# A change to a kernel

A Trainium2 kernel in raw Bass. Each change is traced through the code before it is run; then its result is given, and at the end why.

## The inputs

From the reference program:

~~~python
D_MODEL = 1024
BATCH = 1
SEQ = 512
DEPTH = 2
N_EVEN = (DEPTH + 1) // 2
N_ODD = DEPTH // 2
MIX_WIDTH = D_MODEL
HALF = MIX_WIDTH // 2
ML_HEADS = 4
ML_HD = HALF // ML_HEADS
ML_CHUNK = 64
FOX_HEADS = 8
FOX_HD = HALF // FOX_HEADS
FOX_QBLOCK = 128
SSM_HEADDIM = 64
SSM_HEADS = HALF // SSM_HEADDIM
SSM_GROUPS = 2
SSM_HPG = SSM_HEADS // SSM_GROUPS
SSM_STATE = 128
SSM_CONV = 4
SSM_CHUNK = 128
SSM_CONV_CH = HALF + 2 * SSM_GROUPS * SSM_STATE
POOL_WINDOWS = (2, 4, 8, 16)
POOL_GROUPS = 4
POOL_GW = HALF // POOL_GROUPS
D_FF = 256 * ((8 * D_MODEL // 3 + 255) // 256)
FFN_CONV = 3
EVEN_IN = 4 * HALF + 2 * ML_HEADS + 3 * HALF + FOX_HEADS
ODD_IN = HALF + SSM_CONV_CH + SSM_HEADS + HALF
LN_EPS = 1e-5
ALPHA = (2.0 * DEPTH) ** 0.25
BETA = (8.0 * DEPTH) ** -0.25
DEPTH_2 = 1
GDN_HEADS = 8
GDN_DK = 128
GDN_DV = 128
GDN_CONV = 4
GDN_CHUNK = 64
DSA_HEADS = 8
DSA_KV_HEADS = 2
DSA_DH = 128
IDX_HEADS = 8
IDX_DIM = 64
TOPK_MAX = 256
Q_BLOCK = 128
D_FF_2 = 2816
def setup_inputs(seed=0):
    out = dict(first_inputs(seed))
    for name, value in second_inputs(seed + 1).items():
        if name != "x":
            out[name + "_2"] = value
    return out
def setup_inputs(seed=0):
    import zlib
    import numpy as np
    out = dict(_drawn_inputs(seed))
    spreads = {}
    factors = {'ev_ml_norm': 8.0,
     'od_conv_b': 5.307,
     'od_d_skip': 7.016,
     'od_ssm_norm': 6.774,
     'od_pool_b': 6.859,
     'ffn_conv_b': 4.346,
     'norm1_g_2': 3.493,
     'gdn_norm_g_2': 7.94,
     'idx_k_norm_g_2': 6.529,
     'branch_gate_b_2': 8.0,
     'norm2_g_2': 11.831,
     'ffn_conv_b_2': 11.519,
     'final_g_2': 8.267}
    for name, (base, spread) in spreads.items():
        noise = np.random.default_rng([zlib.crc32(name.encode()), seed]).standard_normal(out[name].shape)
        drawn = base * np.exp(spread * noise) if base else spread * noise
        out[name] = __import__('jax').numpy.asarray(drawn.astype(out[name].dtype))
    for name, factor in factors.items():
        out[name] = (out[name] * factor).astype(out[name].dtype)
    return out
~~~

## The kernel

This version passes the check below. Parts that the changes do not touch are left out, as marked.

~~~python
from contextlib import ExitStack
import numpy as np
import concourse.bass as bass
from concourse import mybir
ALU = mybir.AluOpType
ACT = mybir.ActivationFunctionType
F32 = mybir.dt.float32
BF16 = mybir.dt.bfloat16
F32R = mybir.dt.float32r
AX_X = mybir.AxisListType.X
P = 128
SEQ = 512
TILES = SEQ // P
DM = 1024
# ... lines 15 to 21 left out
RMS_EPS = 1e-6
# ... lines 23 to 25 left out
SLOTS = 6
# ... lines 27 to 31 left out
BLOCK = 32
XBC_AT = (0, 1, 2, 3, 4, 6, 5, 7)
# ... lines 34 to 61 left out
K_ID, K_MT, K_MQ, K_CNT, K_SEL = 0, P, 2 * P, 3 * P, 3 * P + 64
# ... lines 63 to 67 left out
    def next(self, *key):
        self.n += 1
        if key:
            self.marks[key] = self.n
        return 1
    def mark(self, *key):
        self.marks[key] = self.n
    def find(self, *key):
        return self.marks.get(key, 1)
def build_program(nc, stream, params, brow, poolw, consts, xt, xn, gains, out, marks):
    with ExitStack() as ctx:
# ... lines 79 to 82 left out
        arena = sb("arena", [P, 62, SEQ])
        with nc.sbuf_tensor("ring", [P, SLOTS, 8 * P], F32) as ring:
            pass
        wlo = sb("wlo", [P, SLOTS, 8 * P], F32R)
        whi = sb("whi", [P, SLOTS, 8 * P], F32R)
# ... lines 88 to 90 left out
        xhi, xlo = xs[:, 0:8, :], xs[:, 8:16, :]
# ... lines 92 to 97 left out
        inv128 = sb("inv128", [P, P])
        small = sb("small", [P, 256])
        pw = sb("pw", [P, TILES, P])
        bank = [ctx.enter_context(nc.psum_tensor(f"bank{b}", [P, SEQ], F32)) for b in range(8)]
        ident = con[:, K_ID:K_ID + P]
# ... lines 103 to 109 left out
        U, MIX = arena[:, 8:16, :], arena[:, 16:24, :]
# ... lines 111 to 120 left out
        tensor_out, scalar_out, vector_out, gpsimd_out = sem("tensor_out"), sem("scalar_out"), sem("vector_out"), sem("gpsimd_out")
        tensor_at, scalar_at, vector_at, gpsimd_at = (Counts(marks.setdefault(n, {})) for n in ("tensor", "scalar", "vector", "gpsimd"))
        SCALAR, VECTOR = (scalar_out, scalar_at), (vector_out, vector_at)
# ... lines 124 to 132 left out
        def _(sp):
# ... lines 134 to 144 left out
            for u in range(SLOTS, UNITS):
# ... lines 146 to 148 left out
                if u in gains_at:
                    n, semaphore, at, key = gains_at[u]
# ... lines 151 to 179 left out
        gq, gk, gv = arena[:, 24:32, :], arena[:, 32:40, :], arena[:, 40:48, :]
        gqkv_at = [8 + j if j < 8 else j - 8 if j < 16 else j for j in range(24)]
        z2 = arena[:, 8:16, :]
        def heads(block):
            return block.rearrange("p (h n) -> p h n", h=4)
# ... lines 185 to 192 left out
        gdn_work = []
        for g in range(2):
            G = dict(zip(("gam", "eg", "kb"), (heads(arena[:, 48 + 3 * g + i, :]) for i in range(3))))
            G |= dict(zip(("at", "u", "kbg", "kd", "vb", "qq"), (heads(scratch[:, 8 * g + i, :]) for i in range(6))))
            pairs = scratch[:, 8 * g + 6:8 * g + 8, :].rearrange("p a n -> p (a n)")
            G["pairs"] = pairs
# ... lines 199 to 212 stand in the diff
            if name == "mo":
                return bank[7]
# ... lines 215 to 221 left out
        def tile(b):
            return bank[b][:, :].rearrange("p (h n) -> p h n", h=4)
# ... lines 224 to 239 left out
        floor, square, scale = ([arena[:, 56 + 3 * g + i, :] for g in range(2)] for i in range(3))
# ... lines 241 to 282 left out
        def _(pe):
            reader = {}
            def claim(b):
                if b in reader:
                    (semaphore, at), key = reader[b]
                    pe.wait_ge(semaphore, at.find(*key))
            def unit_split(u):
                pe.wait_ge(wlo_done, u + 1)
            def products(out, wcols, xs3, first, last):
                (ah, al), (bh, bl) = wcols, xs3
                nc.tensor.matmul(out, ah, bh, start=first, stop=False)
                nc.tensor.matmul(out, ah, bl, start=False, stop=False)
                return nc.tensor.matmul(out, al, bh, start=False, stop=last)
# ... lines 296 to 312 left out
            def run_moving(name, n):
                kk = 8 * P // n
# ... lines 315 to 326 left out
            def piece(name, j, k):
                u, b = FIRST[name] + j, int(bank_of(name, j).name[4:])
                if k == 0:
                    claim(b)
                    unit_split(u)
                w = slice(k * P, (k + 1) * P)
                m = products(bank[b][:], (whi[:, u % SLOTS, w], wlo[:, u % SLOTS, w]), (xhi[:, k, :], xlo[:, k, :]), k == 0, k == DC - 1)
                if k == DC - 1:
                    m.then_inc(units_done, 1)
# ... lines 336 to 342 stand in the diff
                    if j not in waited:
                        waited.add(j)
                        unit_split(u0 + j)
                    if (j, tt) not in waited:
                        waited.add((j, tt))
                        ready(j, tt)
                    b, s, t, w = 2 * tt + half, (u0 + j) % SLOTS, slice(tt * P, (tt + 1) * P), slice(half * SEQ, (half + 1) * SEQ)
# ... lines 350 to 357 stand in the diff
                for j in range(head):
                    for tt in tiles[0]:
                        for half in (0, 1):
                            part(j, tt, half)
                for j in range(head):
                    for tt in tiles[1]:
# ... lines 364 to 725 left out
            if True:
                def four(b, l, r, rows=P, n=P):
                    for hh in range(4):
                        m = nc.tensor.matmul(tile(b)[0:rows, hh, 0:n], l(hh), r(hh), start=True, stop=True)
                    return m
# ... lines 731 to 735 left out
                def early_gates(i):
                    c, g = divmod(i, 2)
                    cs = slice(c * P, (c + 1) * P)
# ... lines 739 to 744 left out
                def early_scores(i):
                    c, g = divmod(i, 2)
                    cs = slice(c * P, (c + 1) * P)
# ... lines 748 to 761 left out
                def within_unit(j):
                    if 18 <= j < 22:
                        early_scores(2 * (j - 18))
# ... lines 765 to 770 stand in the diff
                        claim(b)
# ... lines 772 to 829 stand in the diff
                            pe.wait_ge(gpsimd_out, gpsimd_at.find("kbg", t))
# ... lines 831 to 836 stand in the diff
                        if c:
                            pe.wait_ge(vector_out, vector_at.find("r", t))
                        else:
# ... lines 840 to 848 stand in the diff
                            if c:
                                m = nc.tensor.matmul(tile(b + 1)[:, hh, :], state[:, g, hh, :], G["eg"][:, hh, :], start=False, stop=True)
                        m.then_inc(tensor_out, tensor_at.next("o", t))
                        reader[b + 1] = (VECTOR, ("og", t))
                        if c < TILES - 1:
                            claim(b + 2)
# ... lines 855 to 867 stand in the diff
        def _(act):
            A = nc.scalar.activation
            split = [0]
            def split_units(end):
                for v in range(split[0], min(end, UNITS - 1) + 1):
                    act.wait_ge(ring_sem[v % SLOTS], 16 * (v // SLOTS + 1))
                    A(whi[:, v % SLOTS, :], ring[:, v % SLOTS, :], ACT.Copy).then_inc(whi_done, 1)
                split[0] = max(split[0], end + 1)
# ... lines 876 to 878 left out
            def split_operand(name, src, ready=None):
                for k in range(DC):
                    if ready is not None:
                        act.wait_ge(vector_out, vector_at.find(*ready, k))
# ... lines 883 to 889 stand in the diff
                    else:
                        act.wait_ge(vector_out, vector_at.find("mixed", (tt, g)))
                A(xhi[:, :, cs], MIX[:, :, cs], ACT.Copy).then_inc(scalar_out, scalar_at.next("xh", "mix2", tt))
            def evac(name, func, dst, bias=0.0, scale=1.0, wait=None):
                for j in range(COUNT[name]):
# ... lines 895 to 897 left out
                    b = bias(j) if callable(bias) else bias
# ... lines 899 to 903 left out
            def double_norm():
                end = FIRST["down1"] + COUNT["down1"]
                def inverse_root(dst, src, eps, scale, name, tt):
                    A(dst, src, ACT.Ln, bias=epsilon(eps), scale=scale).then_inc(scalar_out, scalar_at.next())
                    act.wait_ge(scalar_out, scalar_at.n)
                    A(dst, dst, ACT.Exp, scale=-0.5).then_inc(scalar_out, scalar_at.next("root", name, tt))
# ... lines 910 to 912 left out
                def mean_square(tt):
                    act.wait_ge(vector_out, vector_at.find("layered", tt))
                    A(XN[:, tt, :], XT[:, tt, :], ACT.Square, accum_out=stats(tt, 14, 15)).then_inc(scalar_out, scalar_at.next())
                    act.wait_ge(scalar_out, scalar_at.n)
                    inverse_root(stats(tt, 15, 16), stats(tt, 14, 15), RMS_EPS, 1.0 / DM, "rms1", tt)
                    if tt < 2:
                        act.wait_ge(scalar_out, scalar_at.n)
                        A(XN[:, tt, :], XT[:, tt, :], ACT.Copy, scale=stats(tt, 15, 16)).then_inc(scalar_out, scalar_at.next("normed", "rms1", tt))
                def turned(tt, g):
                    act.wait_ge(tensor_out, tensor_at.find("turned", "rms1", tt, g))
                    for c in range(4 * g, 4 * g + 4):
                        src, cs = bank[2 * tt + g][:, (c % 4) * P:(c % 4 + 1) * P], slice(tt * P, (tt + 1) * P)
# ... lines 925 to 949 left out
            def token_norm(name, nxt, eps, gain, bias=None):
                split_units(FIRST[name] + COUNT[name] + 1)
                source = 14 if bias is None else 13
                def root(tt):
                    act.wait_ge(vector_out, vector_at.find("variance", nxt, tt))
                    A(stats(tt, 15, 16), stats(tt, source, source + 1), ACT.Sqrt, bias=epsilon(eps)).then_inc(scalar_out, scalar_at.next("root", nxt, tt))
                def turned(tt, g):
                    act.wait_ge(tensor_out, tensor_at.find("turned", nxt, tt, g))
                    for c in range(4 * g, 4 * g + 4):
                        A(U[:, c, tt * P:(tt + 1) * P], bank[2 * tt + g][:, (c % 4) * P:(c % 4 + 1) * P], ACT.Identity, scale=col(gain, c),
                          bias=0.0 if bias is None else col(bias, c)).then_inc(scalar_out, scalar_at.next("x32", nxt, tt, g))
# ... lines 961 to 1251 left out
            if True:
# ... lines 1253 to 1258 left out
                for j in range(24):
# ... lines 1260 to 1262 left out
                    if 1 <= j <= 16:
                        done = arena[:, 24 + gqkv_at[j - 1], :]
# ... lines 1265 to 1290 left out
                for j in range(DC):
                    unit_done("gatea", j)
                    act.wait_ge(vector_out, vector_at.find("adiag", 7))
                    if j >= 2:
                        act.wait_ge(vector_out, vector_at.find("gated", j - 2))
                    A(gate_high[:, j % 2, :], bank_of("gatea", j)[:], ACT.Tanh, bias=small[:, 216 + j:217 + j], scale=0.5).then_inc(scalar_out, scalar_at.next("read", "gatea", j))
                    A(z2[:, j, :], z2[:, j, :], ACT.Silu).then_inc(scalar_out, scalar_at.next("z2", j))
                    act.wait_ge(vector_out, vector_at.find("read", "gqkv", 16 + j))
                    A(gv[:, j, :], gv[:, j, :], ACT.Silu).then_inc(scalar_out, scalar_at.next("gqkv", 16 + j))
                act.preload_act_table_set("natural_log_exp_and_others")
# ... lines 1301 to 1306 stand in the diff
                        act.wait_ge(tensor_out, tensor_at.find("gb", t))
                        decay(G["gam"], b, c, g, "gam", t)
                        act.wait_ge(tensor_out, tensor_at.find("ge", t))
                        A(G["eg"], tile(b + 2), ACT.Exp).then_inc(scalar_out, scalar_at.next("eg", t))
                    elif part == 1:
                        act.wait_ge(tensor_out, tensor_at.find("vt", t))
                        for hh in range(4):
# ... lines 1314 to 1345 stand in the diff
                scalar_at.mark("stage", "rms2")
            ffn(2)
            token_norm("down2", "rmsf", RMS_EPS, None)
        @block.gpsimd
        def _(pool):
            nc.gpsimd.memset(inv128[:], 1.0 / P).then_inc(gpsimd_out, gpsimd_at.next())
            nc.gpsimd.memset(ones[:], 1.0).then_inc(gpsimd_out, gpsimd_at.next())
            nc.gpsimd.memset(small[:, 250:251], LN_EPS).then_inc(gpsimd_out, gpsimd_at.next())
            nc.gpsimd.memset(small[:, 251:252], RMS_EPS).then_inc(gpsimd_out, gpsimd_at.next())
# ... lines 1355 to 1389 left out
            for c, g, part in gdn_order:
                t, G = (c, g), gdn_work[g]
                if part == 0:
                    m = slice(c * 8 + 4 * g, c * 8 + 4 * g + 4)
                    pool.wait_ge(gpsimd_out, gpsimd_at.n)
                    if c:
                        pool.wait_ge(tensor_out, tensor_at.find("vn", (c - 1, g)))
                    for b in range(4):
                        q = slice(b * BLOCK, (b + 1) * BLOCK)
                        nc.gpsimd.tensor_copy(G["u"][q, :, q], upper_diag[q, m, :]).then_inc(gpsimd_out, gpsimd_at.next())
# ... lines 1400 to 1417 stand in the diff
        def _(dve):
            V = nc.vector
            STT = nc.vector.scalar_tensor_tensor
            split = [0]
            def split_units(end):
                for v in range(split[0], min(end, UNITS - 1) + 1):
                    dve.wait_ge(whi_done, v + 1)
                    V.tensor_tensor(wlo[:, v % SLOTS, :], ring[:, v % SLOTS, :], whi[:, v % SLOTS, :], ALU.subtract).then_inc(wlo_done, 1)
                split[0] = max(split[0], end + 1)
# ... lines 1427 to 1434 left out
                    V.tensor_tensor(xlo[:, k, :], src[:, k, :], xhi[:, k, :], ALU.subtract).then_inc(vector_out, vector_at.next("xl", name, k))
# ... lines 1436 to 1438 left out
                V.tensor_tensor(xlo[:, c, t], U[:, c, t], xhi[:, c, t], ALU.subtract).then_inc(vector_out, vector_at.next("xl", name, tt, g))
# ... lines 1440 to 1446 left out
            def mean_square(tt, *key):
                dve.wait_ge(vector_out, vector_at.n)
                STT(stats(tt, 14, 15), stats(tt, 12, 13), stats(tt, 12, 13), stats(tt, 13, 14), ALU.mult, ALU.add).then_inc(vector_out, vector_at.next(*key))
            def inverse_root(name, tt, c=15):
                dve.wait_ge(scalar_out, scalar_at.find("root", name, tt))
                V.reciprocal(stats(tt, c, c + 1), stats(tt, c, c + 1)).then_inc(vector_out, vector_at.next())
                dve.wait_ge(vector_out, vector_at.n)
# ... lines 1454 to 1511 left out
                def scaled(tt):
                    dve.wait_ge(scalar_out, scalar_at.find("root", "rms1", tt))
                    dve.wait_ge(vector_out, vector_at.find("layered", tt))
                    V.tensor_scalar(XN[:, tt, :], XT[:, tt, :], stats(tt, 15, 16), None, ALU.mult).then_inc(vector_out, vector_at.next("normed", "rms1", tt))
# ... lines 1516 to 1618 left out
                V.tensor_tensor(xlo[:, k, :], MIX[:, k, :], xhi[:, k, :], ALU.subtract).then_inc(vector_out, vector_at.next("xl", "mix0", k))
# ... lines 1620 to 1663 left out
                V.tensor_tensor(xlo[:, k, :], MIX[:, k, :] if k < 4 else pool_out[k - 4], xhi[:, k, :], ALU.subtract).then_inc(vector_out, vector_at.next("xl", "mix1", k))
# ... lines 1665 to 1721 left out
                V.tensor_tensor(xlo[:, k, :], U[:, k, :], xhi[:, k, :], ALU.subtract).then_inc(vector_out, vector_at.next("xl", "x", k))
# ... lines 1723 to 1938 left out
            if True:
# ... lines 1940 to 1949 left out
                for j in range(24):
# ... lines 1951 to 1960 left out
                    at = gqkv_at[j]
# ... lines 1962 to 1990 left out
                for j in range(DC):
# ... lines 1992 to 1998 left out
                    dve.wait_ge(scalar_out, scalar_at.find("z2", j))
                    STT(z2[:, j, :], gate_high[:, j % 2, :], 1.0, z2[:, j, :], ALU.add, ALU.mult).then_inc(vector_out, vector_at.next("gated", j))
                def gate_columns(x, c, g):
# ... lines 2002 to 2048 stand in the diff
                                if c:
# ... lines 2050 to 2068 stand in the diff
            ffn(2)
            token_norm("down2", "rmsf", 1.0, "final", lambda: dve.wait_ge(gb_sem, 16 * 5))
def lay_out(inp):
    f = {k: np.asarray(v) for k, v in inp.items()}
    units = []
    def stationary(w, padded=None):
        k, n = w.shape
        for j in range(n // P):
            units.append(w[:, j * P:(j + 1) * P].reshape(DC, P, P).transpose(1, 0, 2).reshape(P, 8 * P))
# ... lines 2078 to 2084 left out
        for x, part in enumerate(parts):
# ... lines 2086 to 2109 left out
    for at in XBC_AT:
# ... lines 2111 to 2162 left out
        for part in (0, 32, 64):
# ... lines 2164 to 2171 left out
def kernel(**inputs):
# ... lines 2173 to 2176 left out
    for _ in range(2):
        nc = _bacc.Bacc("TRN2", target_bir_lowering=False, num_devices=1, dynamic_dma_scratch_size=1024)
        args = [nc.dram_tensor(k, v.shape, F32, kind="ExternalInput").ap() for k, v in arrays.items()]
        args.append(nc.dram_tensor("out", (SEQ, DM), F32, kind="ExternalOutput").ap())
# ... lines 2181 to 2184 left out
~~~

## The check

Each version is built for the chip and then run in the instruction-level simulator with its race detector on. The run must end, and the outputs must be finite and agree with the reference within bounds. A version can fail by a data race, a semaphore race, a deadlock, NaN or inf, wrong values, a read of memory that it has not written, or a refusal by the build. The simulator fills memory that was never written with NaN and refuses most reads of bytes that still belong to an earlier tile.

## Change 1, to the kernel above

~~~diff
--- before.py
+++ after.py
@@ -199,14 +199,22 @@
             G["t6"], G["x5"], G["x6"], G["t5"] = (pairs[:, 256 * i:256 * (i + 1)].rearrange("p (h n) -> p h n", h=4) for i in range(4))
             gdn_work.append(G)
         state = arena[:, 58:60, :].rearrange("p g (h n) -> p g h n", h=4)
-        HALF_STEP, STEPS = 5, 10
+        LAG, STEPS = 4, 9
         out2_splits = {(0, 1): FIRST["out2"] + 3, (1, 0): FIRST["out2"] + 4, (1, 1): FIRST["out2"] + 5}
         gdn_order = []
-        for n in range(STEPS * TILES + HALF_STEP):
+        for n in range(STEPS * TILES + LAG):
             if n < STEPS * TILES:
                 gdn_order.append((n // STEPS, 0, n % STEPS))
-            if n >= HALF_STEP:
-                gdn_order.append(((n - HALF_STEP) // STEPS, 1, (n - HALF_STEP) % STEPS))
+            if n >= LAG:
+                gdn_order.append(((n - LAG) // STEPS, 1, (n - LAG) % STEPS))
+        def head_squares(c, g):
+            return gdn_work[g]["kd" if c < TILES - 1 else "gam"]
+        def roots(c, g):
+            return gdn_work[g]["kd" if c < TILES - 1 else "kb"]
+        def query_squares(c, g):
+            return gdn_work[g]["qq"] if c < TILES - 1 else heads(arena[:, 56 + g, :])
+        def outputs(c, g):
+            return gq[:, 4 * g:4 * g + 4, c * P:(c + 1) * P]
         def bank_of(name, j):
             if name in ("fq", "fk"):
                 return bank[4 + j % 2]
@@ -336,7 +344,7 @@
                     reader[b] = (VECTOR if name == "fq" else SCALAR, ("read", name, j))
             def token_parts(name, slot, ready):
                 n, u0 = COUNT[name], FIRST[name]
-                waited, claimed, done = set(), set(), {}
+                waited, claimed, begun, done = set(), set(), set(), {}
                 def part(j, tt, half):
                     if (j, tt, half) in done:
                         return done[j, tt, half]
@@ -350,8 +358,23 @@
                     if b not in claimed:
                         claimed.add(b)
                         claim(b)
-                    done[j, tt, half] = products(bank[b][:], (xhi[:, slot(j), t], xlo[:, slot(j), t]), (whi[:, s, w], wlo[:, s, w]), j == 0, j == n - 1)
+                    if (j, tt, half) in begun:
+                        done[j, tt, half] = nc.tensor.matmul(bank[b][:], xlo[:, slot(j), t], whi[:, s, w], start=False, stop=j == n - 1)
+                    else:
+                        done[j, tt, half] = products(bank[b][:], (xhi[:, slot(j), t], xlo[:, slot(j), t]), (whi[:, s, w], wlo[:, s, w]), j == 0, j == n - 1)
                     return done[j, tt, half]
+                def high(j, tt, half):
+                    if j not in waited:
+                        waited.add(j)
+                        unit_split(u0 + j)
+                    b, s, t, w = 2 * tt + half, (u0 + j) % SLOTS, slice(tt * P, (tt + 1) * P), slice(half * SEQ, (half + 1) * SEQ)
+                    if b not in claimed:
+                        claimed.add(b)
+                        claim(b)
+                    begun.add((j, tt, half))
+                    nc.tensor.matmul(bank[b][:], xhi[:, slot(j), t], whi[:, s, w], start=j == 0, stop=False)
+                    nc.tensor.matmul(bank[b][:], xhi[:, slot(j), t], wlo[:, s, w], start=False, stop=False)
+                part.high = high
                 return part
             def token_products(name, part, nxt, head=2, tiles=((2, 3, 0), (1,))):
                 n, tail = COUNT[name], COUNT[name] - TAIL
@@ -765,6 +788,12 @@
                         early_scores(2 * (j - 18) + 1)
                 run_units("gqkv", VECTOR, after=after_unit, middle=within_unit)
                 run_units("gatea", SCALAR)
+                def mean_square(c, g):
+                    claim(4 * g + 3)
+                    pe.wait_ge(vector_out, vector_at.find("sq", (c, g)))
+                    nc.tensor.matmul(bank[4 * g + 3][:], inv128[:], head_squares(c, g).rearrange("p h n -> p (h n)"), start=True, stop=True).then_inc(tensor_out, tensor_at.next("ms", (c, g)))
+                    reader[4 * g + 3] = (SCALAR, ("log", (c, g)))
+                out2_part = token_parts("out2", lambda k: k, lambda k, tt: pe.wait_ge(vector_out, vector_at.find("xl", "mix2", tt)))
                 for c, g, part in gdn_order:
                     cs, t, b, G = slice(c * P, (c + 1) * P), (c, g), 4 * g, gdn_work[g]
                     if part == 0:
@@ -772,58 +801,58 @@
                         decay(b, g, cs).then_inc(tensor_out, tensor_at.next("gb", t))
                         reader[b] = (SCALAR, ("gam", t))
                         claim(b + 1)
+                        if c:
+                            pe.wait_ge(scalar_out, scalar_at.find("sq", (c - 1, g)))
                         four(b + 1, lambda hh: spread_rows(2, 4 * g + hh), lambda hh: parts(2, 1)[0:72, cs]).then_inc(tensor_out, tensor_at.next("bb", t))
                         reader[b + 1] = (VECTOR, ("kb", t))
                         claim(b + 2)
                         four(b + 2, lambda hh: spread_rows(2, 4 * g + hh), lambda hh: parts(2, 0)[0:72, cs]).then_inc(tensor_out, tensor_at.next("ge", t))
                         reader[b + 2] = (SCALAR, ("eg", t))
-                        claim(b + 3)
-                        pe.wait_ge(scalar_out, scalar_at.find("gqkv", 15))
-                        four(b + 3, lambda hh: gk[:, 4 * g + hh, cs], lambda hh: gq[:, 4 * g + hh, cs]).then_inc(tensor_out, tensor_at.next("kq", t))
-                        reader[b + 3] = (VECTOR, ("att", t))
+                        if c:
+                            mean_square(c - 1, g)
                     elif part == 1:
-                        def key_products():
-                            claim(b + 1)
-                            pe.wait_ge(vector_out, vector_at.find("kb", t))
-                            four(b + 1, lambda hh: gk[:, 4 * g + hh, cs], lambda hh: G["kb"][:, hh, :]).then_inc(tensor_out, tensor_at.next("kk", t))
-                            reader[b + 1] = (VECTOR, ("at", t))
-                        if c:
-                            key_products()
-                        claim(b)
-                        for hh in range(4):
-                            m = nc.tensor.transpose(tile(b)[:, hh, :], gk[:, 4 * g + hh, cs], ident)
-                        m.then_inc(tensor_out, tensor_at.next("kt", t))
-                        reader[b] = (VECTOR, ("kd", t))
+                        claim(b + 1)
+                        pe.wait_ge(vector_out, vector_at.find("kb", t))
+                        four(b + 1, lambda hh: gk[:, 4 * g + hh, cs], lambda hh: G["kb"][:, hh, :]).then_inc(tensor_out, tensor_at.next("kk", t))
+                        reader[b + 1] = (VECTOR, ("at", t))
                         claim(b + 2)
                         pe.wait_ge(scalar_out, scalar_at.find("gqkv", 23))
                         for hh in range(4):
                             m = nc.tensor.transpose(tile(b + 2)[:, hh, :], gv[:, 4 * g + hh, cs], ident)
                         m.then_inc(tensor_out, tensor_at.next("vt", t))
                         reader[b + 2] = (SCALAR, ("vb", t))
-                        if not c:
-                            key_products()
                     elif part == 2:
-                        claim(b + 3)
+                        claim(b + 1)
                         pe.wait_ge(vector_out, vector_at.find("at", t))
                         pe.wait_ge(gpsimd_out, gpsimd_at.find("placed", t))
-                        four(b + 3, lambda hh: G["at"][:, hh, BLOCK:], lambda hh: G["t5"][:, hh, :], 3 * BLOCK, 64).then_inc(tensor_out, tensor_at.next("x5", t))
-                        reader[b + 3] = (SCALAR, ("x5", t))
+                        four(b + 1, lambda hh: G["at"][:, hh, BLOCK:], lambda hh: G["t5"][:, hh, :], 3 * BLOCK, 64).then_inc(tensor_out, tensor_at.next("x5", t))
+                        reader[b + 1] = (SCALAR, ("x5", t))
                     elif part == 3:
-                        claim(b + 1)
+                        claim(b)
                         pe.wait_ge(scalar_out, scalar_at.find("x5", t))
-                        four(b + 1, lambda hh: G["u"][:, hh, BLOCK:], lambda hh: G["x5"][:, hh, :], 3 * BLOCK, 64).then_inc(tensor_out, tensor_at.next("y5", t))
-                        reader[b + 1] = (VECTOR, ("y5", t))
+                        four(b, lambda hh: G["u"][:, hh, BLOCK:], lambda hh: G["x5"][:, hh, :], 3 * BLOCK, 64).then_inc(tensor_out, tensor_at.next("y5", t))
+                        reader[b] = (VECTOR, ("y5", t))
+                        claim(b + 2)
+                        pe.wait_ge(scalar_out, scalar_at.find("gqkv", 15))
+                        four(b + 2, lambda hh: gk[:, 4 * g + hh, cs], lambda hh: gq[:, 4 * g + hh, cs]).then_inc(tensor_out, tensor_at.next("kq", t))
+                        reader[b + 2] = (VECTOR, ("att", t))
                     elif part == 4:
                         claim(b)
                         pe.wait_ge(vector_out, vector_at.find("t6", t))
                         four(b, lambda hh: G["at"][:, hh, 64:P], lambda hh: G["t6"][:, hh, :], 64, 64).then_inc(tensor_out, tensor_at.next("x6", t))
                         reader[b] = (SCALAR, ("x6", t))
                     elif part == 5:
-                        claim(b + 2)
+                        claim(b + 1)
                         pe.wait_ge(scalar_out, scalar_at.find("x6", t))
                         pe.wait_ge(vector_out, vector_at.find("y5", t))
-                        four(b + 2, lambda hh: G["x6"][:, hh, :], lambda hh: G["u"][:, hh, 64:P], 64, 64).then_inc(tensor_out, tensor_at.next("y6", t))
-                        reader[b + 2] = (SCALAR, ("y6", t))
+                        four(b + 1, lambda hh: G["x6"][:, hh, :], lambda hh: G["u"][:, hh, 64:P], 64, 64).then_inc(tensor_out, tensor_at.next("y6", t))
+                        reader[b + 1] = (SCALAR, ("y6", t))
+                        if c < TILES - 1:
+                            claim(b + 2)
+                            for hh in range(4):
+                                m = nc.tensor.transpose(tile(b + 2)[:, hh, :], gk[:, 4 * g + hh, cs], ident)
+                            m.then_inc(tensor_out, tensor_at.next("kt", t))
+                            reader[b + 2] = (VECTOR, ("kd", t))
                     elif part == 6:
                         if c:
                             claim(b + 3)
@@ -831,6 +860,12 @@
                             pe.wait_ge(vector_out, vector_at.find("s", (c - 1, g)))
                             four(b + 3, lambda hh: G["kbg"][:, hh, :], lambda hh: state[:, g, hh, :]).then_inc(tensor_out, tensor_at.next("ks", t))
                             reader[b + 3] = (VECTOR, ("r", t))
+                        if t == (TILES - 1, 1):
+                            mean_square(TILES - 1, 0)
+                            pe.wait_ge(scalar_out, scalar_at.find("xh", "mix2", 0))
+                            for j in (0, 1):
+                                for half in (0, 1):
+                                    out2_part.high(j, 0, half)
                     elif part == 7:
                         claim(b)
                         pe.wait_ge(scalar_out, scalar_at.find("y6", t))
@@ -840,9 +875,14 @@
                             pe.wait_ge(scalar_out, scalar_at.find("vb", t))
                         four(b, lambda hh: G["u"][:, hh, :], lambda hh: G["vb"][:, hh, :]).then_inc(tensor_out, tensor_at.next("vn", t))
                         reader[b] = (SCALAR, ("vn", t))
-                    elif part == 8:
+                        if t == (TILES - 1, 1):
+                            for j in (2, 3):
+                                for half in (0, 1):
+                                    out2_part.high(j, 0, half)
+                    else:
                         claim(b + 1)
                         pe.wait_ge(scalar_out, scalar_at.find("vn", t))
+                        pe.wait_ge(vector_out, vector_at.find("att", t))
                         pe.wait_ge(vector_out, vector_at.find("qg", t))
                         for hh in range(4):
                             m = nc.tensor.matmul(tile(b + 1)[:, hh, :], G["kb"][:, hh, :], G["gam"][:, hh, :], start=True, stop=c == 0)
@@ -855,13 +895,12 @@
                             pe.wait_ge(vector_out, vector_at.find("kd", t))
                             four(b + 2, lambda hh: G["kd"][:, hh, :], lambda hh: G["kb"][:, hh, :]).then_inc(tensor_out, tensor_at.next("s", t))
                             reader[b + 2] = (VECTOR, ("s", t))
-                    else:
-                        claim(b + 3)
-                        pe.wait_ge(vector_out, vector_at.find("sq", t))
-                        nc.tensor.matmul(bank[b + 3][:], inv128[:], G["gam"].rearrange("p h n -> p (h n)"), start=True, stop=True).then_inc(tensor_out, tensor_at.next("ms", t))
-                        reader[b + 3] = (SCALAR, ("log", t))
+                for j in range(4):
+                    for half in (0, 1):
+                        out2_part(j, 0, half)
+                mean_square(TILES - 1, 1)
                 tensor_at.mark("stage", "mix2")
-                token_products("out2", token_parts("out2", lambda k: k, lambda k, tt: pe.wait_ge(vector_out, vector_at.find("xl", "mix2", tt))), "rms2", head=4, tiles=((0, 1, 2), (3,)))
+                token_products("out2", out2_part, "rms2", head=4, tiles=((0, 1, 2), (3,)))
                 tensor_at.mark("stage", "rms2")
                 ffn(2, "rms2", None)
         @block.scalar
@@ -883,7 +922,7 @@
                     A(xhi[:, k, :], src[:, k, :], ACT.Copy).then_inc(scalar_out, scalar_at.next("xh", name, k))
             def split_tile(tt):
                 cs = slice(tt * P, (tt + 1) * P)
-                act.wait_ge(tensor_out, tensor_at.find("vn", (TILES - 1, 1)))
+                act.wait_ge(tensor_out, tensor_at.find("vn", (TILES - 1, 0)))
                 for g in range(2):
                     if tt < TILES - 1:
                         act.wait_ge(gpsimd_out, gpsimd_at.find("mixed", (tt, g)))
@@ -1301,6 +1340,11 @@
                 act.wait_ge(vector_out, vector_at.find("inverted"))
                 act.wait_ge(vector_out, vector_at.find("gated", DC - 1))
                 act.wait_ge(gpsimd_out, gpsimd_at.find("cleared"))
+                def inverse_root(c, g):
+                    act.wait_ge(tensor_out, tensor_at.find("ms", (c, g)))
+                    A(roots(c, g), tile(4 * g + 3), ACT.Ln, bias=small[:, 253:254]).then_inc(scalar_out, scalar_at.next("log", (c, g)))
+                    act.wait_ge(scalar_out, scalar_at.n)
+                    A(roots(c, g), roots(c, g), ACT.Exp, scale=-0.5).then_inc(scalar_out, scalar_at.next("root", (c, g)))
                 for c, g, part in gdn_order:
                     t, b, G = (c, g), 4 * g, gdn_work[g]
                     if part == 0:
@@ -1314,32 +1358,41 @@
                             A(G["vb"][:, hh, :], tile(b + 2)[:, hh, :], ACT.Copy, scale=gate_column(3, c, g, hh)).then_inc(scalar_out, scalar_at.next("vb", t))
                     elif part == 2:
                         act.wait_ge(tensor_out, tensor_at.find("x5", t))
-                        A(G["x5"][32:64, :, 0:32], tile(b + 3)[0:32, :, 0:32], ACT.Copy).then_inc(scalar_out, scalar_at.next())
-                        A(G["x5"][96:128, :, 32:64], tile(b + 3)[64:96, :, 32:64], ACT.Copy).then_inc(scalar_out, scalar_at.next("x5", t))
-                    elif part == 3:
-                        if t in out2_splits:
-                            split_units(out2_splits[t])
+                        A(G["x5"][32:64, :, 0:32], tile(b + 1)[0:32, :, 0:32], ACT.Copy).then_inc(scalar_out, scalar_at.next())
+                        A(G["x5"][96:128, :, 32:64], tile(b + 1)[64:96, :, 32:64], ACT.Copy).then_inc(scalar_out, scalar_at.next("x5", t))
+                    elif part == 3 and c:
+                        inverse_root(c - 1, g)
                     elif part == 4:
                         act.wait_ge(tensor_out, tensor_at.find("x6", t))
                         A(G["x6"][64:128, :, :], tile(b)[0:64, :, 0:64], ACT.Copy).then_inc(scalar_out, scalar_at.next("x6", t))
                     elif part == 5:
                         act.wait_ge(tensor_out, tensor_at.find("y6", t))
-                        A(G["u"][0:64, :, 64:128], tile(b + 2)[0:64, :, 0:64], ACT.Copy).then_inc(scalar_out, scalar_at.next("y6", t))
+                        A(G["u"][0:64, :, 64:128], tile(b + 1)[0:64, :, 0:64], ACT.Copy).then_inc(scalar_out, scalar_at.next("y6", t))
+                        if t == (TILES - 1, 1):
+                            split_tile(0)
+                    elif part == 6:
+                        if t == (TILES - 1, 1):
+                            inverse_root(TILES - 1, 0)
+                        if c == TILES - 1:
+                            act.wait_ge(gpsimd_out, gpsimd_at.find("placed", (TILES - 1, 1)))
+                        elif c:
+                            act.wait_ge(vector_out, vector_at.find("sq", (c - 1, g)))
+                        A(query_squares(c, g), outputs(c, g), ACT.Square).then_inc(scalar_out, scalar_at.next("qq", t))
+                        if t in out2_splits:
+                            split_units(out2_splits[t])
                     elif part == 7:
                         act.wait_ge(tensor_out, tensor_at.find("vn", t))
                         A(G["kb"], tile(b), ACT.Copy).then_inc(scalar_out, scalar_at.next("vn", t))
                         if t == (TILES - 1, 1):
-                            split_tile(0)
+                            split_tile(1)
                     elif part == 8:
                         act.wait_ge(tensor_out, tensor_at.find("o", t))
-                        A(G["gam"], tile(b + 1), ACT.Square).then_inc(scalar_out, scalar_at.next("sq", t))
-                    elif part == 9:
-                        act.wait_ge(tensor_out, tensor_at.find("ms", t))
-                        A(G["kb"], tile(b + 3), ACT.Ln, bias=small[:, 253:254]).then_inc(scalar_out, scalar_at.next("log", t))
-                        act.wait_ge(scalar_out, scalar_at.n)
-                        A(G["kb"], G["kb"], ACT.Exp, scale=-0.5).then_inc(scalar_out, scalar_at.next("root", t))
-                for tt in (1, 2, 3):
-                    split_tile(tt)
+                        if c < TILES - 1:
+                            act.wait_ge(tensor_out, tensor_at.find("s", t))
+                        A(head_squares(c, g), tile(b + 1), ACT.Square).then_inc(scalar_out, scalar_at.next("sq", t))
+                split_tile(2)
+                inverse_root(TILES - 1, 1)
+                split_tile(3)
                 scalar_at.mark("stage", "mix2")
                 root_ready()
                 token_norm("out2", "rms2", RMS_EPS, "norm2")
@@ -1400,18 +1453,14 @@
                     for dst, b, x in (("t5", 0, 0), ("t5", 2, 1), ("t6", 0, 0), ("t6", 1, 1)):
                         q = slice(b * BLOCK, (b + 1) * BLOCK)
                         nc.gpsimd.tensor_copy(G[dst][q, :, BLOCK * x:BLOCK * (x + 1)], lower_diag[q, m, :]).then_inc(gpsimd_out, gpsimd_at.next("placed", t))
-                elif part == 1:
-                    cs = slice(c * P, (c + 1) * P)
-                    pool.wait_ge(gpsimd_out, gpsimd_at.n)
-                    if c:
-                        pool.wait_ge(vector_out, vector_at.find("kb", t))
-                        pool.wait_ge(scalar_out, scalar_at.find("eg", t))
-                        nc.gpsimd.tensor_tensor(G["kbg"], G["kb"], G["eg"], ALU.mult).then_inc(gpsimd_out, gpsimd_at.next("kbg", t))
-                    nc.gpsimd.tensor_tensor(G["qq"], gq[:, 4 * g:4 * g + 4, cs], gq[:, 4 * g:4 * g + 4, cs], ALU.mult).then_inc(gpsimd_out, gpsimd_at.next("qq", t))
-                elif part == 9 and c < TILES - 1:
-                    cs = slice(c * P, (c + 1) * P)
-                    pool.wait_ge(vector_out, vector_at.find("scaled", t))
-                    nc.gpsimd.tensor_tensor(MIX[:, 4 * g:4 * g + 4, cs], MIX[:, 4 * g:4 * g + 4, cs], G["kbg"], ALU.add).then_inc(gpsimd_out, gpsimd_at.next("mixed", t))
+                elif part == 1 and c:
+                    pool.wait_ge(vector_out, vector_at.find("kb", t))
+                    pool.wait_ge(scalar_out, scalar_at.find("eg", t))
+                    nc.gpsimd.tensor_tensor(G["kbg"], G["kb"], G["eg"], ALU.mult).then_inc(gpsimd_out, gpsimd_at.next("kbg", t))
+                elif part == 5 and c:
+                    done = slice((c - 1) * P, c * P)
+                    pool.wait_ge(vector_out, vector_at.find("scaled", (c - 1, g)))
+                    nc.gpsimd.tensor_tensor(MIX[:, 4 * g:4 * g + 4, done], MIX[:, 4 * g:4 * g + 4, done], outputs(c - 1, g), ALU.add).then_inc(gpsimd_out, gpsimd_at.next("mixed", (c - 1, g)))
             gpsimd_at.mark("stage", "mix2")
             gpsimd_at.mark("stage", "rms2")
         @block.vector
@@ -2002,47 +2051,79 @@
                     n = c * 40 + 8 * x + 4 * g
                     return small[:, n:n + 4].rearrange("p (h a) -> p h a", a=1).to_broadcast([P, 4, P])
                 dve.wait_ge(gpsimd_out, gpsimd_at.find("cleared"))
+                def square_sums(c, g):
+                    dve.wait_ge(scalar_out, scalar_at.find("qq", (c, g)))
+                    dve.wait_ge(scalar_out, scalar_at.find("sq", (c, g)))
+                    STT(head_squares(c, g), query_squares(c, g), RMS_EPS * P * P, head_squares(c, g), ALU.mult, ALU.add).then_inc(vector_out, vector_at.next("sq", (c, g)))
+                def scaled(c, g):
+                    dve.wait_ge(scalar_out, scalar_at.find("root", (c, g)))
+                    dve.wait_ge(vector_out, vector_at.find("og", (c, g)))
+                    V.tensor_tensor(outputs(c, g), outputs(c, g), roots(c, g), ALU.mult).then_inc(vector_out, vector_at.next("scaled", (c, g)))
+                def mixed(c, g):
+                    cs = slice(c * P, (c + 1) * P)
+                    dve.wait_ge(vector_out, vector_at.find("scaled", (c, g)))
+                    V.tensor_tensor(MIX[:, 4 * g:4 * g + 4, cs], MIX[:, 4 * g:4 * g + 4, cs], outputs(c, g), ALU.add).then_inc(vector_out, vector_at.next("mixed", (c, g)))
+                def tile_low(tt):
+                    cs = slice(tt * P, (tt + 1) * P)
+                    dve.wait_ge(scalar_out, scalar_at.find("xh", "mix2", tt))
+                    V.tensor_tensor(xlo[:, :, cs], MIX[:, :, cs], xhi[:, :, cs], ALU.subtract).then_inc(vector_out, vector_at.next("xl", "mix2", tt))
                 for c, g, part in gdn_order:
                     cs, t, b, G = slice(c * P, (c + 1) * P), (c, g), 4 * g, gdn_work[g]
                     decays = small[:, 228 + 4 * g:232 + 4 * g]
-                    gated = G["kbg"] if c < TILES - 1 else G["eg"]
                     if part == 0:
+                        if c:
+                            square_sums(c - 1, g)
                         dve.wait_ge(tensor_out, tensor_at.find("bb", t))
-                        if c:
-                            dve.wait_ge(vector_out, vector_at.find("scaled", (c - 1, g)))
                         V.tensor_tensor(G["kb"], gk[:, 4 * g:4 * g + 4, cs], tile(b + 1), ALU.mult).then_inc(vector_out, vector_at.next("kb", t))
                     elif part == 1:
                         dve.wait_ge(tensor_out, tensor_at.find("kk", t))
                         dve.wait_ge(scalar_out, scalar_at.find("gam", t))
                         STT(G["at"], tile(b + 1), -1.0, G["gam"], ALU.mult, ALU.mult).then_inc(vector_out, vector_at.next("at", t))
-                        dve.wait_ge(tensor_out, tensor_at.find("kq", t))
-                        dve.wait_ge(vector_out, vector_at.n)
-                        V.tensor_tensor(G["gam"], tile(b + 3), G["gam"], ALU.mult).then_inc(vector_out, vector_at.next("att", t))
-                    elif part == 2:
-                        dve.wait_ge(tensor_out, tensor_at.find("kt", t))
-                        V.tensor_tensor(G["kd"], tile(b), gate_columns(2, c, g), ALU.mult).then_inc(vector_out, vector_at.next("kd", t))
                     elif part == 3:
                         dve.wait_ge(tensor_out, tensor_at.find("y5", t))
                         dve.wait_ge(gpsimd_out, gpsimd_at.find("placed", t))
-                        V.tensor_copy(G["t6"][32:64, :, 0:32], tile(b + 1)[0:32, :, 0:32]).then_inc(vector_out, vector_at.next("t6", t))
-                        V.transpose(G["u"][0:32, :, 32:64], tile(b + 1)[0:32, :, 0:32]).then_inc(vector_out, vector_at.next())
-                        V.transpose(G["u"][64:96, :, 96:128], tile(b + 1)[64:96, :, 32:64]).then_inc(vector_out, vector_at.next("y5", t))
+                        V.tensor_copy(G["t6"][32:64, :, 0:32], tile(b)[0:32, :, 0:32]).then_inc(vector_out, vector_at.next("t6", t))
+                        V.transpose(G["u"][0:32, :, 32:64], tile(b)[0:32, :, 0:32]).then_inc(vector_out, vector_at.next())
+                        V.transpose(G["u"][64:96, :, 96:128], tile(b)[64:96, :, 32:64]).then_inc(vector_out, vector_at.next("y5", t))
                     elif part == 4:
+                        dve.wait_ge(tensor_out, tensor_at.find("kq", t))
+                        dve.wait_ge(vector_out, vector_at.find("at", t))
+                        V.tensor_tensor(G["gam"], tile(b + 2), G["gam"], ALU.mult).then_inc(vector_out, vector_at.next("att", t))
+                        if c:
+                            scaled(c - 1, g)
+                    elif part == 5:
+                        if t == (TILES - 1, 1):
+                            square_sums(TILES - 1, 0)
                         dve.wait_ge(scalar_out, scalar_at.find("eg", t))
                         V.tensor_copy(decays, G["eg"][:, :, P - 1]).then_inc(vector_out, vector_at.next())
                         if c:
                             dve.wait_ge(gpsimd_out, gpsimd_at.find("kbg", t))
                         dve.wait_ge(vector_out, vector_at.n)
                         V.tensor_tensor(G["eg"], gq[:, 4 * g:4 * g + 4, cs], G["eg"], ALU.mult).then_inc(vector_out, vector_at.next("qg", t))
-                    elif part == 6 and c:
-                        dve.wait_ge(tensor_out, tensor_at.find("ks", t))
-                        dve.wait_ge(scalar_out, scalar_at.find("vb", t))
-                        V.tensor_tensor(G["vb"], G["vb"], tile(b + 3), ALU.subtract).then_inc(vector_out, vector_at.next("r", t))
+                    elif part == 6:
+                        if c:
+                            dve.wait_ge(tensor_out, tensor_at.find("ks", t))
+                            dve.wait_ge(scalar_out, scalar_at.find("vb", t))
+                            V.tensor_tensor(G["vb"], G["vb"], tile(b + 3), ALU.subtract).then_inc(vector_out, vector_at.next("r", t))
+                        if c < TILES - 1:
+                            dve.wait_ge(tensor_out, tensor_at.find("kt", t))
+                            if c:
+                                dve.wait_ge(vector_out, vector_at.find("scaled", (c - 1, g)))
+                            V.tensor_tensor(G["kd"], tile(b + 2), gate_columns(2, c, g), ALU.mult).then_inc(vector_out, vector_at.next("kd", t))
+                        if t in out2_splits:
+                            split_units(out2_splits[t])
+                    elif part == 7:
+                        if t == (TILES - 1, 1):
+                            scaled(TILES - 1, 0)
+                            mixed(TILES - 1, 0)
                     elif part == 8:
-                        dve.wait_ge(scalar_out, scalar_at.find("sq", t))
-                        dve.wait_ge(gpsimd_out, gpsimd_at.find("qq", t))
-                        STT(G["gam"], G["qq"], RMS_EPS * P * P, G["gam"], ALU.mult, ALU.add).then_inc(vector_out, vector_at.next("sq", t))
-                        STT(gated, tile(b + 1), small[:, 224:225], z2[:, 4 * g:4 * g + 4, cs], ALU.mult, ALU.mult).then_inc(vector_out, vector_at.next("og", t))
+                        if t == (TILES - 1, 1):
+                            dve.wait_ge(tensor_out, tensor_at.find("vn", t))
+                            tile_low(0)
+                        dve.wait_ge(tensor_out, tensor_at.find("o", t))
+                        dve.wait_ge(scalar_out, scalar_at.find("qq", t))
+                        dve.wait_ge(vector_out, vector_at.find("qg", t))
+                        STT(outputs(c, g), tile(b + 1), small[:, 224:225], z2[:, 4 * g:4 * g + 4, cs], ALU.mult, ALU.mult).then_inc(vector_out, vector_at.next("og", t))
                         if c < TILES - 1:
                             dve.wait_ge(tensor_out, tensor_at.find("s", t))
                             for hh in range(4):
@@ -2050,19 +2131,12 @@
                                     STT(state[:, g, hh, :], state[:, g, hh, :], decays[:, hh:hh + 1], tile(b + 2)[:, hh, :], ALU.mult, ALU.add).then_inc(vector_out, vector_at.next("s", t))
                                 else:
                                     V.tensor_copy(state[:, g, hh, :], tile(b + 2)[:, hh, :]).then_inc(vector_out, vector_at.next("s", t))
-                    elif part == 9:
-                        dve.wait_ge(scalar_out, scalar_at.find("root", t))
-                        dve.wait_ge(vector_out, vector_at.find("og", t))
-                        V.tensor_tensor(gated, gated, G["kb"], ALU.mult).then_inc(vector_out, vector_at.next("scaled", t))
-                        if c == TILES - 1:
-                            dve.wait_ge(vector_out, vector_at.n)
-                            V.tensor_tensor(MIX[:, 4 * g:4 * g + 4, cs], MIX[:, 4 * g:4 * g + 4, cs], gated, ALU.add).then_inc(vector_out, vector_at.next("mixed", t))
-                    if part == 5 and t in out2_splits:
-                        split_units(out2_splits[t])
-                for tt in range(TILES):
-                    cs = slice(tt * P, (tt + 1) * P)
-                    dve.wait_ge(scalar_out, scalar_at.find("xh", "mix2", tt))
-                    V.tensor_tensor(xlo[:, :, cs], MIX[:, :, cs], xhi[:, :, cs], ALU.subtract).then_inc(vector_out, vector_at.next("xl", "mix2", tt))
+                square_sums(TILES - 1, 1)
+                tile_low(1)
+                tile_low(2)
+                scaled(TILES - 1, 1)
+                mixed(TILES - 1, 1)
+                tile_low(3)
                 vector_at.mark("stage", "mix2")
                 token_norm("out2", "rms2", 1.0, "root", lambda: None)
                 vector_at.mark("stage", "rms2")
~~~

### Trace

1. Hunks in order.
- Schedule: `HALF_STEP, STEPS = 5, 10` becomes `LAG, STEPS = 4, 9`. Helpers place squares in `kd` or `gam`, roots in `kd` or `kb`, query squares in `qq` or arena 56+g, and outputs in `gq`.
- `token_parts`: adds `begun` and `high`, so two of three out2 products can run before the low part.
- PE: `mean_square` on bank 4g+3. x5 moves to b+1, y5 to b, kq to b+2 in part 3, y6 to b+1, kt to b+2 in part 5. Early out2 products go to banks 0 and 1.
- Scalar: `split_tile` waits on vn(3,0). The inverse root moves to part 3 of the next c, and the query Square to part 6.
- GpSimd: part 1 does only `kbg`; `mixed` moves to part 5 of the next c.
- DVE: `square_sums`, `scaled`, `mixed` and `tile_low` are spread over the parts. The output gate no longer follows a wait on scalar `sq`.

2. Order by hand. `gdn_order` runs n=0..39. Trip n=9 gives (1,0,0), then (0,1,5). Trip n=31 gives (3,0,4), (3,1,0). n=35 gives (3,0,8), (3,1,4); n=36 gives (3,1,5); n=39 gives (3,1,8). All 36 steps of each group appear.

3. Bank b, c=1: gb (reader gam), y5 (reader VECTOR y5), x6 (SCALAR x6), vn (SCALAR vn). Each write is preceded by `claim(b)`. The t6 copy and both transposes read b, and "y5" marks the last.

4. Bank b+1: bb, kk, x5, y6, o. Two engines read o: scalar Square and DVE `og`. The reader map holds only `og`. In part 0 of the next c, `pe.wait_ge(scalar_out, scalar_at.find("sq", (c - 1, g)))` covers the other. At the end, bank 1 is claimed after `mean_square(3,0)` waited on vector "sq", which itself waited on scalar "sq". Bank 5 is likewise behind `mean_square(3,1)`. No overwrite comes early.

5. Do those two readers of b+1 collide with each other? DVE waits on o, qq and qg. Scalar waits on o, plus s when c<3. The old code had DVE wait on scalar `sq` first; that wait now sits only in `square_sums`. For c=3 both engines can therefore read the bank together. The Trainium skill's PSUM page says two engines on one bank and quadrant collide, reads against reads included. So on silicon this is a hazard. Both accesses are reads, so no byte depends on their order; an ordinary race rule concerns a write. The printed lines do not show whether the simulator counts it. It stays open as the chief risk.

6. Bank b+2: ge/eg, vt/vb, kq/att, kt/kd, s. Part 3 claims after vb, part 5 after att, part 8 after kd. For c=3 neither kt nor s is issued, and att is the last reader, which out2 claims. Bank b+3: ms(c-1) after r(c-1), ks after log(c-1). At (3,1) part 6, bank 3's reader is r(3,0), then log(3,0).

7. Removed waits. Part 0 lost the gqkv 15 wait, and kk at c=0 no longer follows gqkv 23. kk waits on vector `kb`; DVE had waited for `z2` at j=7, issued by scalar after gqkv 15. That chain orders `gk`. kq keeps its own gqkv 15 wait.

8. `gam`: scalar decay writes it after gb(c), which PE completes after o(c-1). DVE att rewrites it after kq and `at`. PE o now waits on att. At c=3 the Square overwrites it after o. `eg`: qg waits on `kbg`.

9. `kd`, c=1: part 0 `square_sums(0,g)` updates it, PE ms reads it, scalar Ln/Exp writes it after ms, `scaled(0,g)` reads it, and part 6 rewrites it after `find("scaled", (c - 1, g))`. Scalar's part 8 Square first waits on s, the last read of the keys. `qq`: part 6 waits on vector sq(c-1). Closed.

10. Is gq tile c still needed when `outputs(c, g)` overwrites it? Readers are kq (PE, before o), scalar qq and DVE qg; `og` waits on all three. `scaled` waits on `og`, and GpSimd `mixed` on scaled.

11. Arena 56+g at c=3: the definitions of the diagonal views are left out. The wait on placed(3,1) covers GpSimd's last read of them, and scalar has already passed gb and ge of (3,1). `state` is 58:60, disjoint.

12. Early split. The definition of `scratch` is left out. If it overlays `xs`, xhi is group 0 and xlo group 1. `split_tile(0)` waits on vn(3,0). Group 0's u, vb, at, kbg and pairs are finished by then; `scaled(2,0)` came before r(3,0), which vn awaited. The c=3 squares and roots sit in arena blocks 48..57. `tile_low(0)` waits on vn(3,1), which retires group 1 in the same way. `split_tile(1)` and `split_tile(2)` write xhi only.

13. `high` for j=0..3: banks 0 and 1, start only at j=0. The later low product has start=False, so the sum has its three terms once, with no other clear of those banks. `done` then makes `token_products` skip them. Units 0..5 fit the six slots. Scalar and DVE both split at part 6, and scalar's waits there do not need DVE's part 6 of that t.

14. Cycles at the tail. PE (3,1) part 6 needs vector sq(3,0) (DVE part 5) and xh 0 (scalar part 5, after y6 from PE part 5). Scalar part 6 needs ms(3,0), then DVE part 7 needs its root. DVE part 8 needs vn(3,1), which needs r from part 6. PE's low products need xl 0; then ms(3,1) needs sq(3,1), whose DVE operation precedes `tile_low(1)`. `split_tile(2)` precedes `inverse_root(3,1)`. No cycle.

15. Middle trip c=2: GpSimd part 5 needs scaled(1,g) from DVE part 4, which needs the scalar root from part 3, which needs ms from part 0. GpSimd's part 1 came earlier, so `kbg` is not held back.

16. Legality: each STT and tensor_tensor has at most one PSUM tensor, GpSimd touches SBUF only, and the shapes of `square_sums`, `scaled`, `mixed` and `kbg` are [P,4,128]. Square, Ln, Exp and Copy are functions this phase already used.

17. Weighing: data hazards, cycles and arithmetic close. The riskiest new access is the joint read of bank b+1, real on silicon; its bytes are protected against overwriting by the PE wait on scalar `sq`. The forecast is a pass, with a bank conflict as the likeliest failure.

Verdict before the run: it passes the check (chance of passing: 66 in 100).

### Result

The version failed with a data race.

~~~text
PsumBankConflict: PSUM bank conflict (core 0): Activation READ(bank1) and the earlier DVE READ(bank1) both use PSUM bank 1, partitions 0-31, and nothing orders them: the earlier instruction is DVE instruction #1555 and engine Activation is only synchronized with DVE instructions through #1551.
Prior Instruction I-19290 : DVE TensorScalarPtr wait:S[vector_out]>=1287 out=[dt.float32@arena_set+12288:[[31744, 128], [512, 4], [1, 128]]] in=[dt.float32@bank1_set:[[512, 128], [1, 512]], dt.float32@small_set+224:[[256, 128], [1, 1]], dt.float32@arena_set+4096:[[31744, 128], [512, 4], [1, 128]]] op0=AluOpType.mult reverse0=False op1=AluOpType.mult reverse1=False apply_transpose=False is_tensor_scalar_addr=False is_scalar_tensor_tensor=True is_tensor_tensor_scan=False negate_second_output=False  update:S[vector_out]++1
Current Instruction I-15129 : ACT Activation wait:S[tensor_out]>=498 out=[dt.float32@scratch_set+1536:[[8192, 128], [1, 512]]] in=[dt.float32@bank1_set:[[512, 128], [1, 512]], 0, 1, 0] func=ActivationFunctionType.Square  update:S[scalar_out]++1
~~~

## Trying a fix

Step 5 names this fault. DVE #1555 is `og` for (0,0): bank 1 into arena 12288, block 24. Activation, synchronized through #1551, runs `sq` from that bank into scratch 1536, block 3, `kd`. `og` must wait on `sq` again, the removed order.

~~~diff
--- before.py
+++ after.py
@@ -2123,4 +2123,5 @@
                         dve.wait_ge(tensor_out, tensor_at.find("o", t))
                         dve.wait_ge(scalar_out, scalar_at.find("qq", t))
+                        dve.wait_ge(scalar_out, scalar_at.find("sq", t))
                         dve.wait_ge(vector_out, vector_at.find("qg", t))
                         STT(outputs(c, g), tile(b + 1), small[:, 224:225], z2[:, 4 * g:4 * g + 4, cs], ALU.mult, ALU.mult).then_inc(vector_out, vector_at.next("og", t))
~~~

The wait puts `og` after the Square for every c and both groups. No cycle appears: the Square needs `o` and, for c<3, `s`, which need only DVE work up to part 6. The other banks have one reading engine between claims. The run stopped at (0,0), so a fault in the handovers between chunks or the early out2 split may have been hidden; that is the remaining risk. Chance of passing: 80 in 100.

The patched version failed with a data race.

~~~text
RaceCondition: Serialization hazard (Pool instruction with Q7 core 0 reading SBUF partitions 32-47 then Pool instruction with Q7 core 2 reading SBUF partitions 32-47): the earlier instruction is Pool instruction #74 and engine Pool is only synchronized with Pool instructions through #66 when the current instruction issues; two Q7 cores both reading, or both writing, the same 16 SBUF partitions at the same time can corrupt data and hang the Pool engine (seen on trn2 hardware). Make the Pool engine wait for the earlier instruction's completion before it issues the current one.
Earlier instruction:
I-15899 :  PL TensorCopy out=[dt.float32@scratch_set+265248:[[8192, 32], [64, 4], [1, 32]]] in=[dt.float32@arena_set+1046784:[[31744, 32], [1, 128]]]  update:S[gpsimd_out]++1
Current instruction:
[cut]
~~~

### A second try, on top of the first

The bank conflict is gone; a fault it hid now shows. Pool #74 is the last `placed` copy of (1,0): out 265248 is partition 32, block 6 plus 32, `t6` with b=1, and core 0 works on 32-47. The current instruction is cut; it is likely the next one, `kbg` of (1,0), over 128 partitions, where core 2 has 32-47. The change dropped `pool.wait_ge(gpsimd_out, gpsimd_at.n)` from part 1, and waits on `kb` and `eg` do not cover the Pool copies of the same (c,g) in part 0. Part 5 has the same slip: `mixed` in (c,0,5) follows the copies of (c,1,0), and in (c,1,5) those of (c+1,0,0), for c=1 and 2; (3,0,5) follows (3,1,0). Both branches need a wait for Pool's latest count.

~~~diff
--- before.py
+++ after.py
@@ -1455,4 +1455,5 @@
                         nc.gpsimd.tensor_copy(G[dst][q, :, BLOCK * x:BLOCK * (x + 1)], lower_diag[q, m, :]).then_inc(gpsimd_out, gpsimd_at.next("placed", t))
                 elif part == 1 and c:
+                    pool.wait_ge(gpsimd_out, gpsimd_at.n)
                     pool.wait_ge(vector_out, vector_at.find("kb", t))
                     pool.wait_ge(scalar_out, scalar_at.find("eg", t))
@@ -1460,4 +1461,5 @@
                 elif part == 5 and c:
                     done = slice((c - 1) * P, c * P)
+                    pool.wait_ge(gpsimd_out, gpsimd_at.n)
                     pool.wait_ge(vector_out, vector_at.find("scaled", (c - 1, g)))
                     nc.gpsimd.tensor_tensor(MIX[:, 4 * g:4 * g + 4, done], MIX[:, 4 * g:4 * g + 4, done], outputs(c - 1, g), ALU.add).then_inc(gpsimd_out, gpsimd_at.next("mixed", (c - 1, g)))
~~~

Each wait names Pool's own count of instructions already issued, so it adds no cycle and no increment. Part 0 already waits so before its copies, and copies of one quadrant start at the same partition, so a core keeps its partitions. With parts 1 and 5 covered, every change of start partition in this loop is fenced. The run reached only chunk 1, so the c=3 buffers and the overlay of `scratch` by the early split remain untested. Chance of passing: 77 in 100.

The patched version passed the check.

The pass confirms both repairs together; the second run had already shown the reported bank conflict of (0,0) gone, and nothing was run on a chip. The current Pool instruction is cut from the message: that it is `kbg` of (1,0) rests on the printed order, and no message named a part 5 pair. The patch cures both faults. It gives up the overlap of `og` with the Square and, for c<3, with the product `s`; the part 0 PE wait on `sq` becomes redundant. "every change of start partition in this loop is fenced" is false: part 0's copies change quadrant with no printed wait between them, safely, as each quadrant keeps its cores.

## Why change 1 failed

Two rules decide the case. The Trainium skill's PSUM page says that ScalarE and VectorE reads of one bank and quadrant at once raise `PSUM_COLLISION` and mostly return wrong data. The old part 8 held them apart with `dve.wait_ge(scalar_out, scalar_at.find("sq", t))`. A chip would be harmed whenever the two reads overlap (not run).

The second rule is in the Pool message: two Q7 cores must not both read, or both write, the same 16 partitions at once. Cores are counted from the operand's start partition, so a quadrant copy that starts at partition 32, 64 or 96 and a full-width operation give the same partitions to different cores. Before the change, part 1 waited on Pool's own count and then issued a full-width operation even at c=0. That wait stood between the copies and the later `mixed` in part 9, which therefore needed no such wait of its own. The change dropped the wait and moved `mixed` to part 5, where it follows the other group's copies directly.

The trace in hindsight. Step 5 found the bank pair and cited the right rule, yet left it open because both accesses are reads: "an ordinary race rule concerns a write". The cited page counts reads against reads, so the step should have closed as a finding. Its clause that "no byte depends on their order" holds for either order but not for an overlap, in which colliding readers mostly get wrong data.

It also gave the exposure as c=3 only. For c<3 the extra wait on "s" follows the tensor engine and says nothing about DVE's `og` read, so the pair was unordered from c=0.

Step 4 checked that no later PE write arrives early, which is a different question from whether the two readers can overlap. Step 17 called the joint read "real on silicon" but still forecast a pass, resting on an unseen checker rule.

The Pool fault was missed altogether. Step 7 lists removed waits without `pool.wait_ge(gpsimd_out, gpsimd_at.n)`, and step 16 checks GpSimd only for memory and shapes. Step 2 had the order needed: (1,0,0) is followed by (0,1,5), and the same pattern at later c puts `mixed` right behind partial copies. Step 17's statement that the data hazards close was false on both counts. The removed lines of the diff showed both lost orders before the run.

To carry over. When a change removes or moves a PSUM access or a wait that orders one, list every access to each PSUM bank and check that the accesses of different engines to the same quadrant are ordered with each other, reads included. A wait that protects the bank from the next write does not do that. When it removes or moves a Pool instruction or Pool's wait on itself, list the start partitions of the Pool instructions that have no wait between them and keep a wait where different cores would touch the same partitions.
